# A change to a kernel

A Trainium2 kernel in raw Bass. Each change is traced through the code before it is run; then its result is given, and at the end why.

## The inputs

From the reference program:

~~~python
D_MODEL = 1024
BATCH = 1
SEQ = 512
DEPTH = 1
GRID_W = 64
CTX_LEN = 256
CHUNK = 128
RET_HEADS = 4
RET_DK = 128
RET_DV = 128
ML_HEADS = 4
ML_DH = 128
RET_W = RET_HEADS * RET_DK
RET_VW = RET_HEADS * RET_DV
ML_W = ML_HEADS * ML_DH
N_ML_GATES = 4 * ML_HEADS
FFN_HIDDEN = -((-8 * D_MODEL) // (3 * 256)) * 256
ROPE_BASE = 10000.0
EPS = 1e-6
IN_WIDTHS = (RET_W, RET_W, RET_VW, RET_VW, ML_W, ML_W, ML_W, ML_W, N_ML_GATES, D_MODEL, D_MODEL)
IN_COLS = sum(IN_WIDTHS)
DEPTH_2 = 4
N_MIXERS = 3
N_A = (DEPTH_2 + 2) // 3
N_B = (DEPTH_2 + 1) // 3
N_C = DEPTH_2 // 3
NORM_EPS = 1e-6
Q_BLOCK = 128
NEG_INF = -1e30
MOD_GAIN = 0.5
A_HEADS = 8
A_Q_RANK = 512
A_KV_RANK = 256
A_NOPE = 128
A_ROPE = 64
A_VDIM = 128
A_WIDTH = A_HEADS * A_VDIM
A_IN = A_Q_RANK + A_KV_RANK + A_ROPE + A_WIDTH
B_HEADS = 16
B_KV_HEADS = 4
B_GROUP = B_HEADS // B_KV_HEADS
B_HDIM = 64
B_WINDOW = 128
B_BLOCK = 128
B_WIDTH = B_HEADS * B_HDIM
B_KVW = B_KV_HEADS * B_HDIM
C_WIDTH = D_MODEL
def setup_inputs(seed=0):
    out = dict(first_inputs(seed))
    for name, value in second_inputs(seed + 1).items():
        if name != "x":
            out[name + "_2"] = value
    return out
def setup_inputs(seed=0):
    import zlib
    import numpy as np
    out = dict(_drawn_inputs(seed))
    spreads = {}
    factors = {'norm1_gain': 5.105,
     'norm2_gain': 8.0,
     'g_pre_2': 7.23,
     'g_post_2': 8.0,
     'a_g_q_2': 8.0,
     'a_g_kv_2': 8.0,
     'b_sink_2': 8.0,
     'c_conv_b_2': 5.258,
     'c_f_freq_2': 8.0}
    for name, (base, spread) in spreads.items():
        noise = np.random.default_rng([zlib.crc32(name.encode()), seed]).standard_normal(out[name].shape)
        drawn = base * np.exp(spread * noise) if base else spread * noise
        out[name] = __import__('jax').numpy.asarray(drawn.astype(out[name].dtype))
    for name, factor in factors.items():
        out[name] = (out[name] * factor).astype(out[name].dtype)
    return out
~~~

## The kernel

This version passes the check below. Parts that the changes do not touch are left out, as marked.

~~~python
import math
from collections import deque
from contextlib import ExitStack
import numpy as np
import concourse.bass as bass
from concourse import mybir
F32 = mybir.dt.float32
F32R = mybir.dt.float32r
ALU = mybir.AluOpType
ACT = mybir.ActivationFunctionType
AX = mybir.AxisListType
P = 128
D = 1024
KD = 8
NC_, NX = 256, 512
T = NC_ + NX
SEGS = ((0, NC_), (NC_, T))
XSEG = ((NC_, T),)
HID = 2816
SLOT = 1024
# ... lines 21 to 27 stand in the diff
    CAT[_n] = (_at, _w)
    _at += _w
NCOLS = _at
class Signal:
    def __init__(self, sem):
        self.sem, self.n, self.at, self.counted = sem, 0, {}, False
    def up(self, *names, by=1):
        if not self.counted:
            self.n += by
            for x in names:
                self.at[x] = self.n
                if isinstance(x, Place):
                    x.by = self
        return self.sem, by
    def of(self, name):
        return self.sem, self.at[name] if self.counted else self.at.get(name, 0)
class Place:
    def __init__(self, i, prev):
        self.i, self.prev, self.by = i, prev, None
class Ring:
    def __init__(self, n):
        self.free = deque((i, None) for i in range(n))
# ... lines 50 to 61 left out
    def wait_ge(self, sem, n):
        if n > self.top.get(sem.name, 0):
            self.top[sem.name] = n
            if self.engine is not None:
                self.engine.wait_ge(sem, n)
# ... lines 67 to 73 left out
    def __init__(self, nk, rhs, src, groups, off, tok=0):
        self.nk, self.rhs, self.src, self.groups, self.off, self.tok = nk, rhs, src, groups, off, tok
        self.banks, self.blocks, self.warm = [], {}, []
def build_program(nc, I, O):
    ctx = ExitStack()
    made = [0]
    def sb(shape, dt=F32, name="t", stack=None):
        made[0] += 1
        return (stack or ctx).enter_context(nc.sbuf_tensor(f"{name}_{made[0]}", shape, dt))
# ... lines 83 to 91 left out
    def dmas(name, n=1):
        x = [Signal(sem(f"{name}{i}")) for i in range(n)]
        landed.extend(x)
        return x
    def emptied(place):
        return place.prev.by.of(place.prev) if place.prev and place.prev.by else (pe.sem, 0)
    NR, NS, AHEAD, NM, NT, NE = 3, 3, 2, 2, 6, 6
    raw = sb([P, NR, SLOT], name="raw")
# ... lines 100 to 108 left out
    cols = sb([P, NCOLS], name="cols")
# ... lines 110 to 116 left out
    TMP = sb([P, NT, T], name="tmp")
# ... lines 118 to 124 left out
    wall = I["wall"]
# ... lines 126 to 185 left out
    sC = ExitStack()
    ZT = {1: sb([P, 1024], name="z", stack=sC), 0: sb([P, 512], name="zc", stack=sC)}
    H2 = {1: [sb([P, NX], name="h2", stack=sC) for _ in range(2)], 0: [sb([P, NC_], name="h2c", stack=sC) for _ in range(2)]}
    W3 = [sb([P, 512], name="w3", stack=sC) for _ in range(2)]
    KF0 = sb([P, 4, 2, 2, 256], name="kf", stack=sC)
    UX = sb([P, 3, 2, NX], name="u", stack=sC)
# ... lines 192 to 197 stand in the diff
    QN = ((HH[:, 7, :], HL[:, 7, :]), (QN1[0][:, :], QN1[1][:, :]))
    CQP = (HH[:, 0:4, :], HL[:, 0:4, :])
    CKP = (HH[:, 4:6, :], HL[:, 4:6, :])
# ... lines 201 to 203 left out
    def col(name, i=0, n=1, p0=0, p1=P):
        a, _ = CAT[name]
        return cols[p0:p1, a + i:a + i + n]
    s_raw, s_mod, s_early = dmas("raw", NR), dmas("mod", NM), dmas("early", NE)
    s_cc, s_cols, s_cb, s_cs, s_mask, s_wd = (dmas(x)[0] for x in ("cc", "cols", "cb", "cs", "mask", "wd"))
# ... lines 209 to 225 stand in the diff
        wt["at"] += width
    def prepare():
        stage("weights", wt["made"])
        wt["made"] += 1
    def align():
        wt["at"] = -(-wt["at"] // 8) * 8
# ... lines 232 to 236 left out
        for _ in range(n):
# ... lines 238 to 240 left out
        while key not in summed:
            pump()
    def mod_group(key, j0, c0, bias, both):
# ... lines 244 to 248 left out
        def end():
# ... lines 250 to 268 left out
    def spread(main, extra):
        n, at = len(main), 0
        for i, f in enumerate(main):
# ... lines 272 to 275 left out
            at = to
    idle_before = {2: 14, 11: 22, 12: 22, 13: 22, ("lat", 0, 0): 12, ("lat", 3, 0): 12, "out": 9, "head": 10,
                   ("tile", True, 0): 17, ("tile", False, 0): 14, ("tile", False, 1): 7}
    def tile_stages(nk, rhs, src, groups, evac, off=0, tok=0, pumps=1, warm=()):
        g = Tile(nk, rhs, src, groups, off, tok)
        g.warm = warm
        def step(k):
# ... lines 283 to 290 left out
    def wide_stages(n, nk, rhs, src, groups, evac, off=0, warm=()):
        gs = [Tile(nk, rhs, src, groups, off) for _ in range(n)]
        gs[0].warm = warm
        def step(k):
# ... lines 295 to 398 left out
    def ret_stages(h):
        box = {}
        def step(t):
# ... lines 402 to 471 left out
    def ml_stages(h):
# ... lines 473 to 479 left out
        def step(n):
# ... lines 481 to 555 left out
        for _ in range(2):
# ... lines 557 to 586 left out
    for half in range(2):
# ... lines 588 to 634 left out
        src = [(dve, ("o", l, k)) for k in range(KD)]
# ... lines 636 to 685 left out
        def transpose(self, u, c):
            n = min(2, len(u["keys"]) - 2 * c)
            b, p = banks.claim(4 + self.nt % 2), self.ptr.take()
            self.nt += 1
            stage("turn", u, c, n, b, p)
            banks.drop(b)
            if 2 * c + n == len(u["keys"]):
                tmps.drop(u["t", 0], u["t", 1])
            self.multiply()
            self.chunk = (u, c, n, p)
# ... lines 696 to 780 left out
        free = [(dve, ("half", l, 6)), *att_free]
# ... lines 782 to 847 left out
    def swa(l, tx, hfree, att_free):
# ... lines 849 to 854 left out
        free = list(att_free)
# ... lines 856 to 881 left out
        def attend_tile(tile):
            for q0 in (2, 4, 0):
                bx = {}
                for i in range(2):
# ... lines 886 to 889 left out
                    end = q0 == 0 and i == 1
                    att.push({"l": l, "kind": "swa", "h": tile, "qt": qt, "i": i, "keys": keys, "box": bx, "done": i == 1, "q0": q0, "n": 2,
                              "pair": tile // 4, "vcol": tile // 2 % 2 * P, "scale": 0.125, "f0": 256, "w": P * len(keys),
                              "cols": (NC_ + b0 * P, NC_ + (b1 + 1) * P, (b0 + 1 - j) * P), "grp": tile // 2, "segs": SEGS,
                              "free": [b2["q2", tile]] + ([b2["kg", tile // 2]] if tile % 2 else []) if end else [],
# ... lines 895 to 914 left out
    SEG = {1: (NC_, NX), 0: (0, NC_)}
    TAB = {1: HHf[:, 0:4096], 0: HHf[:, 4096:5120]}
# ... lines 917 to 924 left out
    def table(name, seg, g, k, c0, c1):
        n = SEG[seg][1]
        h = n // 2
        nk, width, base = (h // P, n, 0) if name == "fwd" else (n // P, h, 2 * (h // P) * n)
        at = base + (g * nk + k) * width
        return TAB[seg][:, at + c0:at + c1]
# ... lines 931 to 939 stand in the diff
            stage("net_in", a, b, z, bk)
            tmps.drop(z)
            i, j = tmps.take(), tmps.take()
            stage("sine", a, 1, bk, n, i, j)
# ... lines 944 to 983 left out
        def spectra(m, following):
            seg = 1 - m // 4
            n = SEG[seg][1]
            nt = n // P
# ... lines 988 to 1028 left out
        def convolve(m):
            seg, q = 1 - m // 4, m % 4
            a, n = SEG[seg]
            nt, h = n // P, n // 2
# ... lines 1033 to 1088 left out
        ahead = all_spectra()
        def stream(ms):
            for m in ms:
                while m not in spec:
                    yield
# ... lines 1094 to 1099 stand in the diff
                    lines.remove(x)
# ... lines 1101 to 1107 stand in the diff
                    for _ in range(2):
                        slot_free[wt["made"]] = tab_end
                        prepare()
                    slot_free[wt["made"]] = tab_end
            n += 1
        assert not more
        tO = []
        for k in range(8):
            tO.append([(dve, ("z_out", m, k % 2)) for m in range(8) if m % 4 == k // 2])
        return layer_out(l, tO, [(dve, ("z_out", 3, 1)), (dve, ("z_out", 7, 1))], SEGS)
    start_free = [(dve, ("ffn", 1, 7)), (pe, last_tile["ffn", 1])]
    def tail(l):
        return [(dve, ("xn", l, 7)), (pool, ("xn", l, 5))]
    tX, hfree = mla(0, 0, tX, (pe, last_tile["ffn", 1]), True, start_free)
# ... lines 1122 to 1128 stand in the diff
    def wait_all(w, *marks):
        for m in marks:
            if m is None:
                continue
            if isinstance(m, Place):
                w.wait_ge(*emptied(m))
            elif isinstance(m, tuple) and isinstance(m[0], Signal):
                w.wait_ge(*m[0].of(m[1]))
            else:
                wait_all(w, *m)
# ... lines 1139 to 1142 left out
    def tensor_program(e, w):
# ... lines 1144 to 1172 left out
        def weights_at(g, k, width=1):
            m, c = g.blocks[k]
            if m in plain:
                w.wait_ge(*s_raw[m % NR].of(m))
# ... lines 1177 to 1346 left out
        def net_2(a, n, j, bk):
            w.wait_ge(*act.of(("sine", a, 1)))
            w.wait_ge(*emptied(bk))
            e.matmul(ps[0:64, bk.i, 0:n], FW[:, 1, :], TMP[0:64, j.i, 0:n], start=True, stop=True).then_inc(*pe.up(("net", a, 2), j))
        def filter_(m, half, k, nt, bk, t, p, free):
            seg = 1 - m // 4
            w.wait_ge(*s_w3[p.i].of(m))
            w.wait_ge(*act.of(("net", SEG[seg][0])))
            w.wait_ge(*emptied(bk))
            x = e.matmul(ps[:, bk.i, :], H2[seg][half][:, k * P:k * P + P], W3[p.i][:, :], start=True, stop=True)
            x.then_inc(*pe.up(("filter", m, half, k), *([p] if half and k == nt - 1 else [])))
        def tab(m, half, b, g, bk, nt):
            w.wait_ge(*dve.of(("filt", m, half, nt - 1)))
            kr_ = kr_of(m)
            for k in range(nt):
                par, k2 = k // (nt // 2), k % (nt // 2)
# ... lines 1363 to 1368 left out
            x.then_inc(*pe.up(("tab", m, half, b), *[("w", i) for i in ends.get((g, nt - 1), [])]))
        def z_turn(m, o, k, n, bk, sl, seg):
            h = n // 2
            w.wait_ge(*dve.of(("fold", m, o)))
            w.wait_ge(*pool.of(("fold", m, o)))
# ... lines 1374 to 1378 left out
            x.then_inc(*pe.up(("zt", m, o, k), *(sl if k == n // 256 - 1 else [])))
        def forward(m, o, f, seg, bk):
            n = SEG[seg][1]
# ... lines 1382 to 1387 stand in the diff
                    z = 512 * k + 256 * g
                    x = e.matmul(ps[:, bk.i, 256 * g:256 * g + 256], table("fwd", seg, g, k, f * P, f * P + P), ZT[seg][:, z:z + 256],
                                 start=k == 0, stop=k == nk - 1)
            x.then_inc(*pe.up(("fwd", m, o, f)))
        def inverse(m, o, f, seg, ib):
            n = SEG[seg][1]
            h, nt = n // 2, n // P
            w.wait_ge(*dve.of(("y", m, o, f)))
            w.wait_ge(*s_tab[2 * seg + 1].of(("inv", seg)))
# ... lines 1397 to 1405 left out
            x.then_inc(*pe.up(("inv", m, o, f)))
# ... lines 1407 to 1413 left out
    def scalar_program(e, w):
        A = e.activation
        def begin():
            e.dma_start(CC[:, 0:16], I["cc1"]).then_inc(*s_cc.up("cc", by=16))
            e.dma_start(cols[:, :], I["cols"]).then_inc(*s_cols.up("cols", by=16))
            for k in range(KD):
                e.dma_start(F[:, k, :], I["x1"][k]).then_inc(*s_x[k].up("x", by=16))
            for m in range(NR):
                e.dma_start(raw[:, m, :], wall[m]).then_inc(*s_raw[m].up(m, by=16))
            w.wait_ge(*pool.of("ones"))
            A(onesr[:, :], ones[:, :], ACT.Copy)
            A(zeror[:, :], ones[:, :], ACT.Copy, scale=0.0).then_inc(*act.up("zeror"))
# ... lines 1426 to 1435 left out
        def rstd(rid, a, b, width, cs, bk, R, summed_):
# ... lines 1437 to 1443 left out
            A(TMP[:, R.i, a:b], TMP[:, R.i, a:b], ACT.Exp, scale=-0.5).then_inc(*act.up(("rstd", rid)))
        def norm_a(gen, k, src, segs, A_, B_, coef, off, R, rname, hfree, t):
            wait_all(w, hfree, coef)
            for s, (a, b) in enumerate(segs):
                w.wait_ge(*dve.of(("na", gen, k, s)))
                A(HH[:, k, a - off:b - off], TMP[:, t.i, a:b], ACT.Identity, bias=B_[s][:, k:k + 1]).then_inc(*act.up(("hh", gen, k, s)))
# ... lines 1450 to 1467 left out
        def split(g, b, src, hi, lo, scale, name, place, extra=None):
# ... lines 1469 to 1479 left out
        def decay(h):
# ... lines 1481 to 1560 left out
        def merge_split(c, g):
            wait_all(w, (dve, ("merge", c)), (pe, g))
            A(HH[:, c, 0:NX], F[:, c, 0:NX], ACT.Copy, scale=0.5).then_inc(*act.up(("Hm", c)))
# ... lines 1564 to 1566 left out
        def ffn_split(half, jj, t):
# ... lines 1568 to 1570 left out
            A(HB[0][:, jj, :], TMP[:, t.i, 0:NX], ACT.Copy).then_inc(*act.up(("hid", half, jj)))
        def setup2(t):
            wait_all(w, (pe, last_tile["ffn", 1]))
            w.wait_ge(*pool.of("ident"))
            A(identr[:, :], ident[:, :], ACT.Copy).then_inc(*act.up("identr"))
            w.wait_ge(*s_ptmp[t.i].of("amask"))
            A(MSK2[:, :], TMP[:, t.i, 0:384], ACT.Copy).then_inc(*act.up("setup2", t))
        def cq(l, c, g, free):
            wait_all(w, (pe, g), free)
            for i, ((a, b), p) in enumerate(zip(g.groups, g.banks)):
                A(CQ[:, c, a:b], ps[:, p.i, 0:b - a], ACT.Copy).then_inc(*act.up(*([("cq", l, c)] if b == T else []), p))
# ... lines 1582 to 1586 left out
        def raw_copy(g, b, src, dst, name):
            wait_all(w, (pe, g), cq_free[name[1]])
            A(dst, src, ACT.Copy).then_inc(*act.up(name, b))
        def silu(l, c, g, t):
            wait_all(w, (pe, g))
            for i, (p, x) in enumerate(zip(g.banks, t)):
                wait_all(w, x)
                n = g.groups[i][1] - g.groups[i][0]
                A(TMP[:, x.i, 0:n], ps[:, p.i, 0:n], ACT.Tanh, scale=0.5).then_inc(*act.up(("sg", l, c, i)))
        def half(l, k, a, hlast):
            wait_all(w, hlast, (act, ("krc", l)) if k == 6 else None, (dve, ("kr", l) if k == 6 else ("latent", l, k)))
            A(HH[:, k, a:T], CQ[:, k, a:T], ACT.Copy).then_inc(*act.up(("half", l, k)))
        def exp(u, s, bk, sm, t):
# ... lines 1600 to 1605 left out
            if u["kind"] == "swa":
                A(S_[:, 3:4], NSINK[:, 2 * h + s:2 * h + s + 1], ACT.Exp, scale=-1.0, bias=S_[:, 1:2]).then_inc(*act.up(("es", l, h, qt, s)))
        def turn(u, c, n, b, p):
            wait_all(w, (pe, ("turn", u["l"], u["h"], u["qt"], c)), p, u["ptfree"])
            A(PT[0][:, p.i, 0:256 * n], ps[:, b.i, 0:256 * n], ACT.Copy).then_inc(*act.up(("pt", u["l"], u["h"], u["qt"], c)))
        def o_split(l, k, a, b, src, att_end):
            wait_all(w, src, att_end)
            A(HH[:, k, a:b], F[:, k, a:b], ACT.Copy).then_inc(*act.up(("o", l, k)))
        def out_take(l, k, a, b, g, ja, j, att_end):
            wait_all(w, (pe, g), (dve, ("o", l, k)))
            for (c0, c1), p in zip(g.groups, g.banks):
                A(F[:, k, c0:c1], ps[:, p.i, 0:c1 - c0], ACT.Copy).then_inc(*act.up(("oc", l, k, c0), p))
# ... lines 1618 to 1622 left out
        def sine(a, n_, bk, n, i, j):
            w.wait_ge(*dve.of(("sine", a, n_)))
            A(TMP[0:64, j.i, 0:n], TMP[0:64, i.i, 0:n], ACT.Sin).then_inc(*act.up(("sine", a, n_), i))
        def net_split(a, n, j, free):
# ... lines 1627 to 1633 stand in the diff
            wait_all(w, (pe, g), t)
            for (a, b), p in zip(g.groups, g.banks):
# ... lines 1636 to 1643 stand in the diff
            if half_ == 0:
                x = A(out, src, ACT.Copy, scale=0.5 / SEG[seg][1])
# ... lines 1646 to 1651 stand in the diff
        do = {"begin": begin, "square": square, "rstd": rstd, "norm_a": norm_a, "weights": weights, "coef1": coef1, "cond2s": cond2s,
              "split": split, "rope": rope, "rope_split": rope_split, "decay": decay, "r_weigh": r_weigh, "r_out": r_out,
              "head_sq": head_sq, "ret_gate": ret_gate, "gates": gates, "ml_logf": ml_logf, "ml_cols": ml_cols, "ml_max": ml_max,
# ... lines 1655 to 1661 stand in the diff
    def vector_program(e, w):
        TT, TS, STT = e.tensor_tensor, e.tensor_scalar, e.scalar_tensor_tensor
        def modulate(buf, c, both, junk_free, last):
# ... lines 1665 to 1672 left out
        def begin():
# ... lines 1674 to 1676 left out
            TS(CC[:, 16:32], CC[:, 16:32], 0.5, None, ALU.mult).then_inc(*dve.up("cc"))
            for n in range(4):
# ... lines 1679 to 1683 left out
                TS(c, t, 0.5, None, ALU.mult).then_inc(*dve.up(("cb1", n), *([t_cb[n % 2]] if n > 1 else [])))
# ... lines 1685 to 1701 left out
        def cond2s(n, t):
# ... lines 1703 to 1707 left out
            TS(c, x, 0.5, None, ALU.mult).then_inc(*dve.up(("cb2", n), t))
        def coef1():
            w.wait_ge(*s_cols.of("cols"))
# ... lines 1711 to 1713 left out
            TT(MODC[:, 0:8], pb[:, :, 1], cols[:, ba:ba + 8], ALU.add).then_inc(*dve.up("sh1", b_shift))
            w.wait_ge(*dve.of(("early", 15)))
            TT(MODX[:, 8:16], MODX[:, 8:16], cols[:, ba + 8:ba + 16], ALU.add)
            TT(MODC[:, 8:16], MODC[:, 8:16], cols[:, ba + 8:ba + 16], ALU.add).then_inc(*dve.up("sc1"))
            w.wait_ge(*dve.of("sc1"))
            STT(COEF[:, 0:8], MODX[:, 8:16], 1.0, col("g1", 0, 8), ALU.add, ALU.mult)
            STT(COEF[:, 8:16], MODC[:, 8:16], 1.0, col("g1", 0, 8), ALU.add, ALU.mult).then_inc(*dve.up("coef1"))
            w.wait_ge(*dve.of("coef1"))
            w.wait_ge(*act.of("lg2"))
            STT(LG, col("decay", 0, 8), 0.0, LGT, ALU.min, ALU.subtract).then_inc(*dve.up("lg"))
# ... lines 1724 to 1740 left out
        def split(g, b, src, hi, lo, scale, name, place, extra=None):
# ... lines 1742 to 1762 left out
        def decay(h):
# ... lines 1764 to 1987 left out
        def weights_of(u, s, sm, t):
# ... lines 1989 to 1997 left out
            TS(TMP[:, t.i, 0:u["w"]], TMP[:, t.i, 0:u["w"]], S_[:, 2:3], None, ALU.mult).then_inc(*dve.up(("prob", l, h, qt, s), sm))
# ... lines 1999 to 2016 left out
        def sine(a, n_, bk, n, i, j):
            y, k = TMP[0:64, i.i, 0:n], TMP[0:64, j.i, 0:n]
            wait_all(w, (pe, ("net", a, n_)), i, j)
            TS(y, ps[0:64, bk.i, 0:n], col("f_b1" if n_ == 1 else "f_b2", p1=64), col("f_freq", p1=64), ALU.add, ALU.mult).then_inc(*dve.up(("s0", a, n_), bk))
            w.wait_ge(*dve.of(("s0", a, n_)))
            TS(k, y, 1.0 / (2 * math.pi), 12582912.0, ALU.mult, ALU.add).then_inc(*dve.up(("s1", a, n_)))
            w.wait_ge(*dve.of(("s1", a, n_)))
            TS(k, k, -12582912.0, None, ALU.add).then_inc(*dve.up(("s2", a, n_)))
# ... lines 2025 to 2028 left out
            TS(y, y, 3.1415925, -3.1415925, ALU.min, ALU.max).then_inc(*dve.up(("sine", a, n_)))
        def conv3(c, g, t):
            cw, _ = CAT["conv_w"]
            for (a, b), p in zip(g.groups, g.banks):
                n, tm, pb = b - a, TMP[:, t.i, a:b], ps[:, p.i, :]
                w.wait_ge(*act.of(("cv", c, a)))
                STT(tm[:, 1:n], pb[:, 0:n - 1], cols[:, cw + c:cw + c + 1], tm[:, 1:n], ALU.mult, ALU.add).then_inc(*dve.up(("cw", c, a)))
                w.wait_ge(*dve.of(("cw", c, a)))
                x = STT(tm[:, 0:n - 1], pb[:, 1:n], cols[:, cw + 48 + c:cw + 49 + c], tm[:, 0:n - 1], ALU.mult, ALU.add)
                x.then_inc(*dve.up(("conv3", c), p))
        def filter_(m, half_, k, nt, bk, t, p, free):
            w.wait_ge(*act.of(("dec", m, half_, k)))
            w.wait_ge(*pe.of(("filter", m, half_, k)))
            wait_all(w, free)
            dec = TMP[:, t.i, 0:256].rearrange("p (o c) -> p o c", o=1).broadcast_to([P, 2, 256])
            x = TT(kr_of(m)[:, 512 * k:512 * k + 512].rearrange("p (o c) -> p o c", o=2), ps[:, bk.i, :].rearrange("p (o c) -> p o c", o=2), dec, ALU.mult)
            x.then_inc(*dve.up(("filt", m, half_, k), bk, t))
        def kf(m, half_, b, nt, seg, bk, kf_, place, t, free):
            w.wait_ge(*act.of(("ke", m, half_, b)))
            w.wait_ge(*pe.of(("tab", m, half_, b)))
            wait_all(w, place, free)
# ... lines 2050 to 2058 stand in the diff
            wait_all(w, sl, (s_u[s.i + 3 * (n == NC_)], ("in", s)) if o == 0 else (dve, ("conv", m, 0, 0)))
            for g in range(2):
                x = TT(fold_at(n, sl, 0)[:, h * g:h * g + h], u[:, 0:h], u[:, h:n][:, ::-1], (ALU.add, ALU.subtract)[g])
            x.then_inc(*dve.up(("fold", m, o)))
        def spectrum(m, o, f, seg, bk, i, j, kf_, tkf, done):
            k2 = kf_[:, f, o, :, :]
            pb = ps[:, bk.i, :].rearrange("p (a b) -> p a b", a=2)
            m1, m2, y = TMP[:, i.i, 0:512], TMP[:, j.i, 0:512], YR[seg][f % 2]
            wait_all(w, (pe, ("fwd", m, o, f)), tkf, i, j)
            TT(m2.rearrange("p (a b) -> p a b", a=2), pb[:, ::-1, :], k2, ALU.mult).then_inc(*dve.up(("sp2", m, o, f)))
            TT(m1.rearrange("p (a b) -> p a b", a=2), pb, k2, ALU.mult).then_inc(*dve.up(("sp1", m, o, f), bk, *([done] if done else [])))
            if f > 1:
                w.wait_ge(*pe.of(("inv", m, o, f - 2)))
# ... lines 2072 to 2075 left out
        def conv_out(m, o, n, seg, q, s0, gs, ib):
            h, nt = n // 2, n // P
            w.wait_ge(*pe.of(("inv", m, o, nt - 1)))
            w.wait_ge(*pool.of(("fold", m, o)))
            w.wait_ge(*dve.of(("fold", m, o)))
# ... lines 2081 to 2101 left out
        do = {"begin": begin, "early": early, "mod": mod, "modsum": modsum, "cond2s": cond2s, "coef1": coef1, "norm_a": norm_a,
              "norm_b": norm_b, "weights": weights, "split": split, "rope": rope, "rope_split": rope_split,
              "decay": decay, "r_score": r_score, "r_weigh": r_weigh, "r_value": r_value, "head_scale": head_scale, "ret_gate": ret_gate,
              "ml_logf": ml_logf, "ml_scan": ml_scan, "ml_cols": ml_cols, "m_score": m_score, "m_weigh": m_weigh, "m_value": m_value,
              "m_out": m_out, "ml_gate": ml_gate, "y_split": y_split, "merge": merge, "merge_split": merge_split, "residual1": residual1,
# ... lines 2107 to 2113 stand in the diff
                do[kind](*args)
    def pool_program(e, w):
        def begin():
# ... lines 2117 to 2120 left out
            e.dma_start(cb[:, :, :], I["cb1"]).then_inc(*s_cb.up("cb1", by=16))
            for n in range(1, NE, 2):
                e.dma_start(EARLY[:, n, :], I["wmod"][n // 2]).then_inc(*s_early[n].up(("early", n), by=16))
# ... lines 2124 to 2126 left out
        def early(k):
            n = 2 * k + 1 + NE
            if n < 2 * KD:
                w.wait_ge(*dve.of(("early", n - NE)))
                e.dma_start(EARLY[:, n % NE, :], I["wmod"][n // 2]).then_inc(*s_early[n % NE].up(("early", n), by=16))
        def cond2(j):
            w.wait_ge(*dve.of(("mod", j)))
            e.dma_start(cb[:, :, :], I["cb2"]).then_inc(*s_cb.up("cb2", by=16))
        def decay(h):
            if h:
                w.wait_ge(*dve.of(("rw", h - 1, 5)))
            e.dma_start(WDS[:, :], I["rel"]).then_inc(*s_wd.up(h, by=16))
        def ctx_in():
            w.wait_ge(*dve.of(("Hm", 7)))
            for k in range(KD):
                e.dma_start(F[:, k, 0:NC_], I["ctx2"][k]).then_inc(*s_ctx.up("ctx", by=16))
        def residual1(c, g, b, t):
            wait_all(w, t)
            e.dma_start(TMP[:, t.i, 0:NX], I["x1"][c, :, NC_:T]).then_inc(*s_ptmp[t.i].up(("x0", c), by=16))
        def setup2(t):
            wait_all(w, t)
            e.dma_start(TMP[:, t.i, 0:384], I["amask"]).then_inc(*s_ptmp[t.i].up("amask", by=16))
        def park(l, k, src):
            wait_all(w, src)
            e.dma_start(xpark[:, k, :], F[:, k, :]).then_inc(*s_park.up(("park", l), by=16))
# ... lines 2152 to 2154 left out
                w.wait_ge(*dve.of(("xs", l, k)))
                e.tensor_tensor(F[:, k, a:b], F[:, k, a:b], XB[:, k, a:b], ALU.add).then_inc(*pool.up(("xn", l, k)))
# ... lines 2157 to 2162 stand in the diff
        def fold(m, o, n, s, sl):
            h = n // 2
            u = US[int(n == NX)][s.i][:, 1, :]
# ... lines 2166 to 2168 left out
            x.then_inc(*pool.up(("fold", m, o)))
# ... lines 2170 to 2174 left out
    def sync_program(e, w):
        def begin():
            for n in range(0, 2 * KD, 2):
                if n >= NE:
                    w.wait_ge(*pe.of(("shift", (n - NE) // 2)))
                e.dma_start(EARLY[:, n % NE, :], I["wm0"][n // 2]).then_inc(*s_early[n % NE].up(("early", n), by=16))
        def coef1():
            w.wait_ge(*dve.of(("early", 15)))
            e.dma_start(CS[:, :, :], I["rope1"]).then_inc(*s_cs.up("cs", by=16))
            e.dma_start(MASK[:, :], I["mask"]).then_inc(*s_mask.up("mask", by=16))
# ... lines 2185 to 2191 stand in the diff
        def setup2(t):
            wait_all(w, (pe, last_tile["ffn", 1]))
            e.dma_start(CS2[:, :, :], I["rope2"]).then_inc(*s_cs2.up("cs2", by=16))
        def out_take(l, k, a, b, g, ja, j, att_end):
            wait_all(w, (s_park, ("park", l)), att_end)
            e.dma_start(XB[:, k, a:b], xpark[:, k, a:b]).then_inc(*s_x[k].up(("xb", l), by=16))
        def out_add(l, k, a, b, segs, R, final):
            if final:
                w.wait_ge(*(pool if k in (1, 3, 5) else dve).of(("xn", l, k)))
                e.dma_start(O["out"][k], F[:, k, NC_:T]).then_inc(*s_out.up("out", by=16))
        def net_in(a, b, z, bk):
            wait_all(w, z)
            e.dma_start(TMP[0:33, z.i, 0:b - a], I["zt"][:, a:b]).then_inc(*s_tmp[z.i].up(("z", a), by=16))
        def w3_in(m, p, free):
            c0 = 256 * (m % 4)
            wait_all(w, p, free)
            for i in range(2):
                e.dma_start(W3[p.i][64 * i:64 * i + 64, :].rearrange("p (o c) -> p o c", o=2), I["w3"][:, 2 * i:2 * i + 2, c0:c0 + 256]).then_inc(
                    *s_w3[p.i].up(m, by=16))
            e.dma_start(DEL[p.i][:, :], I["delta"][:, c0:c0 + 256]).then_inc(*s_del[p.i].up(m, by=16))
        def u_in(seg, i, q, s, free):
            a, n = SEG[seg]
            wait_all(w, s, free)
            for c in range(2):
                t = 8 * i + 2 * q + c
                w.wait_ge(*s_up[up_slot[t]].of(("up", t)))
# ... lines 2218 to 2226 stand in the diff
            if kind in do:
                do[kind](*args)
        w.wait_ge(*s_out.of("out"))
# ... lines 2230 to 2251 left out
def constants():
# ... lines 2253 to 2258 left out
    def angles(n_tok, n_freq, step, per):
# ... lines 2260 to 2262 left out
        inv = np.float32(10000.0) ** (-np.arange(0, n_freq * step, step, dtype=np.float32) / np.float32(per))
        ang = np.concatenate([r[:, None] * inv, c[:, None] * inv], -1).T
        return np.cos(ang), np.sin(ang)
    def table(cs, reps):
        c, s = cs
        return np.stack([np.concatenate([c, c] * reps, 0), np.concatenate([-s, s] * reps, 0)], 1)
# ... lines 2269 to 2275 stand in the diff
def weight_blocks(w, nk, tiles):
    k = w.reshape(nk, P, -1)
    return [k[:, :, c:c + P] for c in tiles]
def wide_blocks(w, nk, tiles):
    k = w.reshape(nk, P, -1)
    first = np.stack([k[:, :, c:c + P] for c in tiles[:3]], 1).reshape(-1, P, P)
    return [first] + weight_blocks(w, nk, tiles[3:])
def pack(groups):
    b = np.concatenate([np.concatenate(g, 0) for g in groups], 0)
    pad = -len(b) % 8
    if pad:
        b = np.concatenate([b, np.zeros((pad, P, P), b.dtype)], 0)
    return b.reshape(-1, 8, P, P).transpose(0, 2, 1, 3).reshape(-1, P, SLOT)
def tok_blocks(w, nk, c0, width):
    k = w.reshape(nk, P, -1)[:, :, c0:c0 + width * P]
    return [k.reshape(nk, P, width, P).transpose(0, 2, 1, 3).reshape(nk * width, P, P)]
# ... lines 2292 to 2313 left out
    for half in range(2):
# ... lines 2315 to 2317 left out
def col_array(inp):
    a = np.zeros((P, NCOLS), np.float32)
    def put(name, v, p0=0):
        o, w = CAT[name]
        v = np.asarray(v)
        a[p0:p0 + v.shape[0], o:o + v.shape[1]] = v
    def feat(v):
        return v.reshape(-1, P).T
# ... lines 2326 to 2338 left out
    put("f_b2", inp["c_f_b2_2"].reshape(64, 1))
    put("f_freq", inp["c_f_freq_2"].reshape(64, 1))
    gb = inp["mlstm_gate_bias"].reshape(4, 4)
    for j in range(4):
        put("gate_b", gb[j].reshape(4, 1), 32 * j)
# ... lines 2344 to 2352 stand in the diff
    x1 = np.concatenate([inp["ctx"][0], inp["x"][0]], 0).T.reshape(KD, P, T)
    def rows(a, b):
        return np.broadcast_to(np.stack([a.reshape(-1), b.reshape(-1)])[None], (P, 2, D))
    m = {"x1": x1, "cols": col_array(inp), "cb1": rows(inp["c"], inp["c_ctx"]), "cb2": rows(inp["c_2"], inp["c_ctx_2"]),
         "ctx2": inp["ctx_2"][0].T.reshape(KD, P, NC_)}
# ... lines 2358 to 2369 left out
def second_block_slots(inp):
# ... lines 2371 to 2390 left out
    def swa():
# ... lines 2392 to 2407 left out
                g += v(2)
        out.append(pack(g))
        out.append(pack([weight_blocks(inp["b_w_out_2"][0], KD, range(0, D, P))]))
# ... lines 2411 to 2425 stand in the diff
    hyena()
    mla(1)
    return out
def plain_table(n):
    t = np.arange(n, dtype=np.float64)[:, None]
# ... lines 2431 to 2450 stand in the diff
    f = np.float32
    t = np.linspace(0.0, 1.0, n, dtype=f)[:, None]
    w = f(2.0 * math.pi / n) * np.arange(n, dtype=f)[:, None]
    bands = np.linspace(1e-4, 15, 16, dtype=f)[None, :]
    return np.concatenate([t, np.cos(bands * w), -np.sin(bands * w)], -1).T
# ... lines 2456 to 2466 left out
~~~

## The check

Each version is built for the chip and then run in the instruction-level simulator with its race detector on. The run must end, and the outputs must be finite and agree with the reference within bounds. A version can fail by a data race, a semaphore race, a deadlock, NaN or inf, wrong values, a read of memory that it has not written, or a refusal by the build. The simulator fills memory that was never written with NaN and refuses most reads of bytes that still belong to an earlier tile.

## Change 1, to the kernel above

~~~diff
--- before.py
+++ after.py
@@ -21,7 +21,7 @@
 NEG = -1e30
 COLS = [("b_ada", 48), ("g1", 8), ("g2", 8), ("gf", 8), ("b_mod", 96), ("g_pre", 32), ("g_post", 32),
         ("gq", 8), ("gkv", 4), ("conv_w", 72), ("conv_b", 24), ("fbias", 16), ("f_b1", 1), ("f_b2", 1),
-        ("f_freq", 1), ("gate_b", 1), ("decay", 8), ("sink", 16), ("tcol", 6), ("sig", 4)]
+        ("f_freq", 1), ("gate_b", 1), ("decay", 8), ("sink", 16), ("tcol", 6), ("sig", 2)]
 CAT = {}
 _at = 0
 for _n, _w in COLS:
@@ -192,6 +192,8 @@
     YC = sb([P, 512], name="yc", stack=sC)
     DEL = [sb([P, 256], name="del", stack=sC) for _ in range(2)]
     FW = sb([64, 2, 64], name="fw", stack=sC)
+    TC = sb([P, 6], name="tc", stack=sC)
+    SG = sb([P, 4], name="sg", stack=sC)
     sC.close()
     sX.close()
     sH.close()
@@ -209,17 +211,22 @@
     s_x, s_tmp, s_ptmp = dmas("x", KD), dmas("tmp", NT), dmas("ptmp", NT)
     s_ctx, s_park, s_cs2, s_out, s_fw = (dmas(x)[0] for x in ("ctx", "park", "cs2", "out", "fw"))
     s_up, s_u = dmas("upark", NT), dmas("u", 6)
-    s_w3, s_del, s_tab = dmas("w3", 2), dmas("del", 2), dmas("tab", 4)
+    s_w3, s_del, s_tab, s_tc = dmas("w3", 2), dmas("del", 2), dmas("tab", 4), dmas("times")[0]
     order = []
     banks, tmps = Ring(8), Ring(NT)
     mring, smr = Ring(NM), Ring(8)
     def stage(kind, *args):
         order.append((kind, args))
-    wt = {"made": 0, "at": 0, "end": {}, "cap": wall.shape[0]}
+    tiles = [*range(220), *(("blocks", 220, x) for x in (0, 8, 16)), ("long", 0), *(("blocks", 220, x) for x in (28, 40, 56)), ("long", 1),
+             *(("blocks", 220, x) for x in (64, 80))]
+    for x in (0, 1, 0, 1, 0, 1, 0):
+        tiles += [("long", 0), ("long", 1)] if x else [("short",)]
+    tiles += range(248, wall.shape[0])
+    wt = {"made": 0, "at": 0, "end": {}, "cap": len(tiles) - 1}
     plain, slot_free, last_h = set(), {}, []
     def block(tile, k, width=1):
         m = wt["at"] // 8
-        while wt["made"] <= min(m + AHEAD, wt["cap"], wall.shape[0] - 1):
+        while wt["made"] <= min(m + AHEAD, wt["cap"]):
             prepare()
         tile.blocks[k] = (m, (wt["at"] % 8) * P)
         wt["end"][m] = (tile, k)
@@ -931,9 +938,8 @@
     def hyena(l, tx, hfree, att_free):
         tH = layer_in(l, tx, hfree)
         stage("fw_in", att_free)
-        w0 = wt["at"] // 8
-        plain.update((w0 + 27, w0 + 31, *range(w0 + 34, w0 + 44)))
-        wt["cap"] = w0 + 43
+        plain.update(i for i, x in enumerate(tiles) if isinstance(x, tuple) and x[0] != "blocks")
+        wt["cap"] = max(plain)
         def network(a, b, free):
             n = b - a
             z, bk = tmps.take(), banks.take()
@@ -1094,6 +1100,10 @@
                 yield from convolve(m)
         lines = [stream(range(4)), stream(range(4, 8))]
         n, more = 0, True
+        for _ in range(4):
+            next(ahead)
+        stage("tables_fill", 1)
+        stage("tables_fill", 0)
         while lines:
             for x in list(lines):
                 if next(x, 1) == 1:
@@ -1101,7 +1111,7 @@
             for _ in range(2 if n % 3 == 0 else 1):
                 if more and next(ahead, 1) == 1:
                     more = False
-                    wt["cap"] = wall.shape[0]
+                    wt["cap"] = len(tiles) - 1
                     align()
                     m = wt["at"] // 8
                     tab_end = [(pe, ("tab", x, 1, b)) for x, b in ((3, 1), (7, 0))]
@@ -1122,7 +1132,7 @@
     tX, hfree = swa(1, tX, hfree, tail(0))
     tX, hfree = hyena(2, tX, hfree, tail(1))
     tX, hfree = mla(3, 1, tX, hfree, False, tail(2))
-    assert wt["made"] == wall.shape[0], (wt["made"], wt["at"])
+    assert wt["made"] == len(tiles), (wt["made"], wt["at"])
     ends = {}
     for m, (g, k) in wt["end"].items():
         ends.setdefault((g, k), []).append(m)
@@ -1382,6 +1392,7 @@
             nk = n // 256
             w.wait_ge(*act.of(("z", m, o, nk - 1)))
             w.wait_ge(*s_tab[2 * seg].of(("fwd", seg)))
+            w.wait_ge(*act.of(("tables", seg)))
             w.wait_ge(*emptied(bk))
             for g in range(2):
                 for k in range(nk):
@@ -1627,7 +1638,9 @@
             wait_all(w, (act, ("sine", a, 2)), free)
             for half in range(2):
                 for r in range(2):
-                    x = A(H2[int(a > 0)][half][64 * r:64 * r + 64, 0:n], TMP[0:64, j.i, 0:n], ACT.Copy, scale=1.0 - 2.0 * half * (1 - r))
+                    for odd in range(2):
+                        x = A(H2[int(a > 0)][half][64 * r:64 * r + 64, odd * (n // 2):(odd + 1) * (n // 2)], TMP[0:64, j.i, odd:n:2],
+                              ACT.Copy, scale=1.0 - 2.0 * half * (1 - r))
             x.then_inc(*act.up(("net", a), j))
         def conv3(c, g, t):
             cw, _ = CAT["conv_w"]
@@ -1636,8 +1649,8 @@
                 A(TMP[:, t.i, a:b], ps[:, p.i, 0:b - a], ACT.Identity, scale=cols[:, cw + 24 + c:cw + 25 + c],
                   bias=col("conv_b", c)).then_inc(*act.up(("cv", c, a)))
         def filter_(m, half_, k, nt, bk, t, p, free):
-            wait_all(w, (s_del[p.i], m), t)
-            A(TMP[:, t.i, 0:256], DEL[p.i][:, :], ACT.Exp, scale=col("tcol", (2 if m < 4 else 0) + k)).then_inc(*act.up(("dec", m, half_, k)))
+            wait_all(w, (s_del[p.i], m), (s_tc, "tc"), t)
+            A(TMP[:, t.i, 0:256], DEL[p.i][:, :], ACT.Exp, scale=TC[:, (2 if m < 4 else 0) + k:(3 if m < 4 else 1) + k]).then_inc(*act.up(("dec", m, half_, k)))
         def kf(m, half_, b, nt, seg, bk, kf_, place, t, free):
             wait_all(w, (pe, ("tab", m, half_, b)), t)
             out, src = TMP[:, t.i, 0:512], ps[:, bk[0].i, :]
@@ -1646,6 +1659,22 @@
             else:
                 x = A(out, src, ACT.Identity, scale=col("sig", 1 - seg))
             x.then_inc(*act.up(("ke", m, half_, b)))
+        def tables_fill(seg):
+            n = SEG[seg][1]
+            h = n // 2
+            w.wait_ge(*dve.of("signs"))
+            for name, nk, nb in (("fwd", h // P, 1), ("inv", 1, h // P)):
+                w.wait_ge(*s_tab[2 * seg + (name == "inv")].of((name, seg)))
+                for g in range(2):
+                    for k in range(nk if name == "fwd" else nb):
+                        for odd in range(2):
+                            if name == "fwd":
+                                dst, src = table(name, seg, g, k, h, n), table(name, seg, 1 - g, k, 0, h)
+                            else:
+                                dst, src = table(name, seg, g, k + nb, 0, h), table(name, seg, 1 - g, k, 0, h)
+                            i = int((g == 1) != (odd == 0))
+                            x = A(dst[:, odd:h:2], src[:, odd:h:2], ACT.Identity, scale=SG[:, i:i + 1])
+            x.then_inc(*act.up(("tables", seg)))
         def z_turn(m, o, k, n, bk, sl, seg):
             w.wait_ge(*pe.of(("zt", m, o, k)))
             A(ZT[seg][:, 512 * k:512 * k + 512], ps[:, bk.i, :], ACT.Copy).then_inc(*act.up(("z", m, o, k), bk))
@@ -1655,7 +1684,7 @@
               "m_score": m_score, "m_weigh": m_weigh, "m_den": m_den, "ml_gate": ml_gate, "y_split": y_split, "merge": merge,
               "merge_split": merge_split, "ffn_gate": ffn_gate, "ffn_split": ffn_split, "setup2": setup2, "cq": cq, "rope_raw": rope_raw,
               "raw_copy": raw_copy, "silu": silu, "half": half, "exp": exp, "turn": turn, "o_split": o_split, "out_take": out_take,
-              "sine": sine, "net_split": net_split, "conv3": conv3, "filter": filter_, "kf": kf, "z_turn": z_turn}
+              "sine": sine, "net_split": net_split, "conv3": conv3, "filter": filter_, "kf": kf, "tables_fill": tables_fill, "z_turn": z_turn}
         for kind, args in order:
             if kind in do:
                 do[kind](*args)
@@ -2050,9 +2079,14 @@
             even = TMP[:, t.i, 0:512].rearrange("p (o c) -> p o c", o=2)
             odd = ps[:, bk[1].i, :].rearrange("p (o c) -> p o c", o=2)
             for i, sign in enumerate((1.0, -1.0)):
-                c = col("sig", 1 - seg + 2 * i) if half_ else sign * 0.5 / SEG[seg][1]
+                c = (SG[:, 3 - seg:4 - seg] if i else col("sig", 1 - seg)) if half_ else sign * 0.5 / SEG[seg][1]
                 x = STT(kf_[:, b + i * (nt // 2), :, half_, :], odd, c, even, ALU.mult, ALU.add)
             x.then_inc(*dve.up(("kf", m, half_, b), *bk, t))
+        def fw_in(free):
+            wait_all(w, free)
+            for i in range(2):
+                TS(SG[:, i:i + 1], col("sig"), (1 - 2 * i) * 2.0 * NX, None, ALU.mult)
+            TS(SG[:, 2:4], col("sig", 0, 2), -1.0, None, ALU.mult).then_inc(*dve.up("signs"))
         def fold(m, o, n, s, sl):
             h = n // 2
             u = US[int(n == NX)][s.i][:, 0, :]
@@ -2107,7 +2141,7 @@
               "coef2": coef2, "ffn_gate": ffn_gate, "ffn_split": ffn_split, "ffn_out": ffn_out, "final_gain": final_gain, "setup2": setup2,
               "coef_in": coef_in, "coef_out": coef_out, "o_split": o_split, "out_take": out_take, "out_add": out_add, "rope_raw": rope_raw,
               "latent": latent, "silu": silu, "half": half, "score": score, "weights_of": weights_of, "turn": turn, "take": take,
-              "sine": sine, "conv3": conv3, "filter": filter_, "kf": kf, "fold": fold,
+              "sine": sine, "conv3": conv3, "filter": filter_, "kf": kf, "fw_in": fw_in, "fold": fold,
               "spectrum": spectrum, "conv_out": conv_out, "z_out": z_out}
         for kind, args in order:
             if kind in do:
@@ -2157,6 +2191,14 @@
         def fw_in(free):
             wait_all(w, free)
             e.dma_start(FW[:, :, :], I["fw"]).then_inc(*s_fw.up("fw", by=16))
+            t0, _ = CAT["tcol"]
+            for a, b in SEGS:
+                nt, at = (b - a) // P, a // P
+                for k in range(nt):
+                    odd, k2 = k // (nt // 2), k % (nt // 2)
+                    for r in range(2):
+                        c = t0 + at + 2 * k2 + r
+                        e.dma_start(TC[64 * r:64 * r + 64, at + k:at + k + 1], I["cols"][odd:P:2, c:c + 1]).then_inc(*s_tc.up("tc", by=16))
         def conv3_park(c, t):
             w.wait_ge(*dve.of(("conv3", c)))
             e.dma_start(upark[c], TMP[:, t.i, :]).then_inc(*s_up[t.i].up(t, ("up", c), by=16))
@@ -2185,7 +2227,27 @@
         def weights(m):
             if m >= NR:
                 w.wait_ge(*(pe.of(("w", m - NR)) if m - NR in plain else wlo.of(m - NR)))
-                e.dma_start(raw[:, m % NR, :], wall[m]).then_inc(*s_raw[m % NR].up(m, by=16))
+                for dst, src in tile_parts(m):
+                    e.dma_start(dst, src).then_inc(*s_raw[m % NR].up(m, by=16))
+        def tile_parts(m):
+            out, s = raw[:, m % NR, :], tiles[m]
+            if isinstance(s, int):
+                return [(out, wall[s])]
+            if s[0] == "blocks":
+                t, c = s[1] + s[2] // 8, s[2] % 8 * P
+                return [(out[:, 0:SLOT - c], wall[t][:, c:SLOT])] + ([(out[:, SLOT - c:SLOT], wall[t + 1][:, 0:c])] if c else [])
+            parts = []
+            for odd in range(2):
+                for r in range(2):
+                    for i in range(2):
+                        if s[0] == "long":
+                            dst = out[64 * r:64 * r + 64, :].rearrange("p (b k f) -> p b k f", b=2, k=4)[:, :, 2 * odd + i, :]
+                            src = wall[232 + 2 * s[1] + i][odd:P:2, 512 * r:512 * r + 256].rearrange("p (b f) -> p b f", b=2)
+                        else:
+                            dst = out[64 * r:64 * r + 64, (2 * i + odd) * P:(2 * i + odd + 1) * P]
+                            src = wall[244][odd:P:2, 512 * i + 256 * r:512 * i + 256 * r + P]
+                        parts.append((dst, src))
+            return parts
         def mod(j, c, slot, both):
             wait_all(w, slot)
             e.dma_start(mraw[:, slot.i, :], I["wmod"][j - 8]).then_inc(*s_mod[slot.i].up(j, by=16))
@@ -2218,9 +2280,13 @@
                 e.dma_start(US[seg][s.i][:, c, :], upark[t, :, a:a + n]).then_inc(*s_u[s.i + 3 * (1 - seg)].up(("in", s), by=16))
         def tables_in(seg):
             wait_all(w, last_h)
-            half = SEG[seg][1] ** 2 // P
-            for i, name in enumerate(("fwd", "inv")):
-                e.dma_start(TAB[seg][:, half * i:half * i + half], I[f"{name}{seg}"]).then_inc(*s_tab[2 * seg + i].up((name, seg), by=16))
+            n = SEG[seg][1]
+            h, nk = n // 2, n // 256
+            fwd, inv = TAB[seg][:, 0:2 * nk * n], TAB[seg][:, 2 * nk * n:4 * nk * n]
+            e.dma_start(fwd.rearrange("p (g f) -> p g f", f=n)[:, :, 0:h], I[f"fwd{seg}"].rearrange("p (g f) -> p g f", f=n)[:, :, 0:h]).then_inc(
+                *s_tab[2 * seg].up(("fwd", seg), by=16))
+            e.dma_start(inv.rearrange("p (g f) -> p g f", g=2)[:, :, 0:nk * h], I[f"inv{seg}"].rearrange("p (g f) -> p g f", g=2)[:, :, 0:nk * h]).then_inc(
+                *s_tab[2 * seg + 1].up(("inv", seg), by=16))
         do = {"begin": begin, "coef1": coef1, "weights": weights, "mod": mod, "setup2": setup2, "out_take": out_take, "out_add": out_add,
               "net_in": net_in, "w3_in": w3_in, "u_in": u_in, "tables_in": tables_in}
         for kind, args in order:
@@ -2269,7 +2335,7 @@
     f = np.float32
     return {"rel": rel.astype(f), "mask": mask.astype(f), "rope1": table(angles(NX, 32, 1, 32), 1).astype(f),
             **half_tables(1, NX), **half_tables(0, NC_),
-            "zt": np.concatenate([network_inputs(n)[:, times(n)] for n in (NC_, NX)], 1).astype(f),
+            "zt": np.concatenate([network_inputs(NC_), network_inputs(NX)], 1).astype(f),
             "delta": np.broadcast_to(np.abs(np.linspace(math.log(1e-2) / 1.5, math.log(1e-2) / 0.3, D, dtype=f))[None], (P, D)).astype(f),
             "rope2": table(angles(NX, 16, 2, 32), 2).astype(f),
             "amask": np.concatenate([np.where(m < p, NEG, 0), 0 * (m + p), np.where(m > p, NEG, 0)], 1).astype(f)}
@@ -2344,9 +2410,9 @@
     put("decay", np.broadcast_to(inp["ret_decay_logit"].reshape(1, 8), (P, 8)))
     put("sink", np.broadcast_to(inp["b_sink_2"].reshape(1, 16), (P, 16)))
     t = np.concatenate([np.linspace(0, 1, NC_, dtype=np.float32), np.linspace(0, 1, NX, dtype=np.float32)])
-    put("tcol", -feat(np.concatenate([t[a:b][times(b - a)] for a, b in SEGS])))
+    put("tcol", -feat(t))
     sign = 1.0 - 2.0 * (np.arange(P) % 2)[:, None]
-    put("sig", np.concatenate([sign / (2 * NX), sign / (2 * NC_), -sign / (2 * NX), -sign / (2 * NC_)], 1))
+    put("sig", np.concatenate([sign / (2 * NX), sign / (2 * NC_)], 1))
     return a
 def layout(inp):
     f = np.asarray
@@ -2411,15 +2477,18 @@
     def hyena():
         w = inp["c_w_in_2"][0]
         out.append(pack([wide_blocks(w, KD, range(0, 3072, P))]))
-        tabs = {n: [filter_table(x, n) for x in plain_table(n)] for n in (NX, NC_)}
-        g = []
+        tabs = [[x for a in plain_table(n) for x in tok_blocks(a, n // P, 0, n // P)[0].reshape(n // P, n // P, P, P)]
+                for n in (NX, NC_)]
+        g, step = [], 0
         for c in range(8):
             g.append(weight_blocks(w, KD, [3072 + P * c]))
-            if c in (2, 5):
-                g.append([tabs[NX][c // 5]])
+            for _ in range(1 if c < 4 else 2):
+                if step % 6 > 1:
+                    g.append([tabs[0][4 * (step // 6) + step % 6 - 2]])
+                step += 1
         out.append(pack(g))
-        for n in (NC_, NX, NC_, NX, NC_, NX, NC_):
-            out.append(pack([[x for x in tabs[n]]]))
+        out.extend([pack([[x] for x in tabs[0]])] * 3)
+        out.extend([pack([[x] for x in tabs[1]])] * 4)
         out.append(pack([weight_blocks(inp["c_w_out_2"][0], KD, range(0, D, P))]))
     mla(0)
     swa()
@@ -2431,20 +2500,12 @@
     f = np.arange(n, dtype=np.float64)[None, :]
     a = np.pi * (((2 * f + 1) * t) % (4 * n)) / (2 * n)
     return np.cos(a).astype(np.float32), np.sin(a).astype(np.float32)
-def times(n):
-    return np.concatenate([np.arange(0, n, 2), np.arange(1, n, 2)])
-def freqs(n):
-    return np.concatenate([np.arange(n // 2), n - 1 - np.arange(n // 2)])
-def filter_table(x, n):
-    h = n // 2
-    b = x[times(n)][:, :h].reshape(2, h // P, P, h // P, P)
-    return b.transpose(3, 0, 1, 2, 4).reshape(-1, P, P)
 def half_tables(seg, n):
     t = np.arange(n // 2, dtype=np.float64)[:, None]
     f = np.arange(n, dtype=np.float64)[None, :]
     a = np.pi * (((2 * f + 1) * (2 * t + 1)) % (8 * n)) / (4 * n)
     s = np.sin(a) * (1 - 2 * (f % 2))
-    x = np.stack([np.cos(a) + s, np.cos(a) - s])[:, :, freqs(n)].astype(np.float32)
+    x = np.stack([np.cos(a) + s, np.cos(a) - s]).astype(np.float32)
     by_t, by_f = x.reshape(-1, P, n), x.transpose(0, 2, 1).reshape(-1, P, n // 2)
     return {f"{k}{seg}": v.transpose(1, 0, 2).reshape(P, -1) for k, v in (("fwd", by_t), ("inv", by_f))}
 def network_inputs(n):
~~~

### Trace

1. The hunks in order.
 - COLS: "sig" goes from 4 columns to 2.
 - SBUF: `TC` [128,6] and `SG` [128,4] join stack sC.
 - Semaphore `s_tc`. A list `tiles` now maps weight tile number to source, and `cap` becomes len(tiles)-1.
 - hyena: `plain` and `cap` come from `tiles`; four `next(ahead)` calls and two `tables_fill` stages go before the loop.
 - PE `forward` gains a wait on `("tables", seg)`.
 - Scalar: `net_split` de-interleaves; `filter_` scales by TC; `tables_fill` is new.
 - Vector: `kf` uses SG; `fw_in` is new and writes SG.
 - Pool: `fw_in` gains 12 DMAs into TC.
 - Sync: `weights` issues the parts from `tile_parts`; `tables_in` loads half tables.
 - Host: zt, tcol and the tables are in natural order; the wall packing changes.

2. Wall packing in `hyena()`. `tok_blocks` returns a one-element list, so `[0]` is a (16,P,P) array and the reshape to (4,4,P,P) is legal. tabs[0] holds eight (4,P,P) items: cos for time tiles 0..3, then sin. Steps run one per c for c 0..3 and two for c 4..7.
 - Blocks: c0 0, c1 8, c2 16, table 24, c3 28, table 36, c4 40, tables 48 and 52, c5 56, c6 64, tables 72 and 76, c7 80, tables 88 and 92.
 - The total is 96 blocks, 12 wall tiles. Starts 0, 8, 16, 28, 40, 56, 64, 80 are exactly those in `tiles`.
 - From wall 220 this ends at 231. Three copies of 4 tiles give 232..243, and four short tiles give 244..247. `range(248, ...)` continues correctly.

3. Is the base 220 right? Old plain tiles were w0+27 and w0+31, with 34..43 after them. In `tiles`, long tiles sit at 223 and 227 and the rest at 230..239, so w0 = 196. The old wall had 10+10 tiles where the new one has 12+16, and len(tiles) = W-8 equals the old length, so the assert is consistent. The lines that fix 196 itself are left out; every printed number agrees with it.

4. A "blocks" part in the middle: x=28 gives t=223, c=512. Columns 0:512 come from wall[223][:,512:1024] and 512:1024 from wall[224][:,0:512], that is, blocks 28..35. For c=0 there is one part. Shapes match.

5. Long tile contents. The old block index was b*4+odd*2+k2, with row p at time 256*k2+2p+odd. New: `dst` is block b, k=2*odd+i, partitions 64r... With p=64r+p', the time is 256i+128r+2p'+odd, so time tile 2i+r, row 2p'+odd. The source `wall[232+2*s[1]+i][odd:P:2, 512*r:...+256]` holds time tile 2i+r with frequency tiles 0 and 1. Sin uses 234+i. Shapes are [64,2,128] on both sides. Short tile: dst block 2i+odd, source column 512i+256r, which is time tile r of cos/sin. Correct. The short tile leaves columns 512:1024 old; the old layout held four real blocks there plus padding, so the tab matmuls have only those four to use.

6. Does a partial load satisfy a wait? Eight parts each call `up(m, by=16)`; `at[m]` is overwritten each time, so `of(m)` is the sum after the last. The next load into the slot is issued only after `pe.of(("w", m - NR))` or `wlo`. No later increment can fill in for an earlier one, the mixing the Trainium skill's DMA page warns of where two DMAs in flight share a semaphore. The same holds for s_tc: twelve increments, one wait for 192.

7. Times. H2 column odd*(n/2)+j now takes `TMP[0:64, j.i, odd:n:2]`, time 2j+odd, as `times` did on the host. For TC, k=odd*(nt/2)+k2 and row 64r+i' need time 256k2+128r+2i'+odd, feature column at+2*k2+r, row 2i'+odd. The DMA reads precisely that. Context: at=0, k 0 and 1. Main: at=2, k 0..3, columns 2..5. `filter_` slices (2 or 0)+k to +1, one column. The sign is kept by `-feat(t)`.

8. Table mirror. Let j be a first-half frequency and f'=n-1-j. Then a' = pi(2t+1)/2 - a, so cos a' = (-1)^t sin a, sin a' = (-1)^t cos a, and the parity factor of f' is -(-1)^j. With x0 = cos a+(-1)^j sin a and x1 = cos a-(-1)^j sin a: x0' = -(-1)^(t+j) x1 and x1' = (-1)^(t+j) x0. The code takes source 1-g. g=0, odd=0 gives i=1, -sign; g=0, odd=1 gives i=0; g=1, odd=0 gives i=0; g=1, odd=1 gives i=1. All four match, the partition carrying t parity for fwd and j parity for inv, where the formula is symmetric.

9. Table addresses. seg 1: n=512, h=256, nk=2. fwd is 0:2048, inv 2048:4096, as `table` has base 2*(h//P)*n = 2048. The fwd DMA fills f 0:256 of each 512; the inv DMA fills 0:512 of each g's 1024, row tiles 0 and 1; the fill writes tiles 2 and 3. seg 0: n=256, nk=1, fwd 512 wide, inv 512 wide, ending at 1024. Every byte of TAB is written by DMA or fill.

10. Order of the fill. Scalar waits `dve.of("signs")` and both s_tab marks before writing. The DMAs were issued after `last_h`, so older HH readers precede the fill. PE `forward` waits `act.of(("tables", seg))`; the increment sits on the last Activation of a strict FIFO queue. `inverse` has no such wait, but it needs `("y", m, o, f)`, which follows `forward` of the same segment, and PE's program has already passed the wait.

11. SG values: sig column 0 is sign/1024; times ±1024 it is exactly ±sign. SG[:,2:4] is -sign/(2NX), -sign/(2NC); `SG[:, 3-seg:4-seg]` picks 2 for seg 1 and 3 for seg 0, equal to the removed columns. Vector's `kf` reads SG with no direct wait, but its wait on `("tab", ...)` lies behind PE's wait for `("filt", ...)` on dve, a higher count than "signs". That is a semaphore chain, so the same-engine stale scalar read described by the Trainium skill's VectorE page does not arise. The [P,1] F32 scalars are legal.

12. Could new stages deadlock or reorder? Old iterations n=0,1,2 advanced `ahead` 2+1+1=4 times; now four steps precede n=0, which keeps the phase of n%3. If both streams merely yielded while `m not in spec`, the order is unchanged. The body of `all_spectra` and the place of `tables_in` are left out; a `tables_in` staged much later than the fill would be the one route to a hang, and nothing printed shows it.

13. Space and reuse: TC and SG add 40 bytes beside FW, minus 8 in cols. Both writers wait `free`, as the FW load does, and their reads end before the layer's xn marks. `names` such as `times` are removed with every printed use.

14. Weighing: mapping, signs, counts and orders all close. The riskiest access is PE reading mirrored table halves that scalar writes, closed by `w.wait_ge(*act.of(("tables", seg)))`. What remains rests on the unseen base 220 and the unseen position of `tables_in`. The forecast is a pass.

Verdict before the run: it passes the check (chance of passing: 85 in 100).

### Result

The version was refused by the build.

~~~text
ValueError: Your last dimension for in_cols ap.ap=[[784, 64]] isn't contiguous! This results in O(n) DMAs for 1 element each. Fix or silence with `dma_start(..., allow_slow_non_contiguous=True)` or `with nc.allow_non_contiguous_dma(reason=...)`, which add [1, 1] padding
  line 2305, in build_program: @block_.gpsimd
  line 2307, in _: pool_program(nc.gpsimd, Gate(e))
  line 2216, in pool_program: do[kind](*args)
  line 2201, in fw_in: e.dma_start(TC[64 * r:64 * r + 64, at + k:at + k + 1], I["cols"][odd:P:2, c:c + 1]).then_inc(*s_tc.up("tc", by=16))
~~~

## Trying a fix

The build refuses a load in Pool's `fw_in`: the DRAM side `in_cols` has the pattern [[784, 64]]. The new `COLS` widths sum to 392, so `odd:P:2` steps 784 elements. `c:c + 1` is one element wide, and the printed pattern holds only that strided dimension, 64 separate elements. All 12 loads into `TC`, added by the change, have this form. A repair can use runs of adjacent columns. A half r needs time tiles r, 2+r and 4+r at either parity, so storing `tcol` on the host as 0, 2, 4, 1, 3, 5 makes them adjacent: four loads of three columns. `filter_` then indexes parity, then tile pair. This keeps `TC` at six columns. The parts in `tile_parts` and `tables_in` end in runs of at least 128 elements.

~~~diff
--- before.py
+++ after.py
@@ -1651,5 +1651,6 @@
         def filter_(m, half_, k, nt, bk, t, p, free):
             wait_all(w, (s_del[p.i], m), (s_tc, "tc"), t)
-            A(TMP[:, t.i, 0:256], DEL[p.i][:, :], ACT.Exp, scale=TC[:, (2 if m < 4 else 0) + k:(3 if m < 4 else 1) + k]).then_inc(*act.up(("dec", m, half_, k)))
+            c = 3 * (k // (nt // 2)) + k % (nt // 2) + (1 if m < 4 else 0)
+            A(TMP[:, t.i, 0:256], DEL[p.i][:, :], ACT.Exp, scale=TC[:, c:c + 1]).then_inc(*act.up(("dec", m, half_, k)))
         def kf(m, half_, b, nt, seg, bk, kf_, place, t, free):
             wait_all(w, (pe, ("tab", m, half_, b)), t)
@@ -2193,11 +2194,8 @@
             e.dma_start(FW[:, :, :], I["fw"]).then_inc(*s_fw.up("fw", by=16))
             t0, _ = CAT["tcol"]
-            for a, b in SEGS:
-                nt, at = (b - a) // P, a // P
-                for k in range(nt):
-                    odd, k2 = k // (nt // 2), k % (nt // 2)
-                    for r in range(2):
-                        c = t0 + at + 2 * k2 + r
-                        e.dma_start(TC[64 * r:64 * r + 64, at + k:at + k + 1], I["cols"][odd:P:2, c:c + 1]).then_inc(*s_tc.up("tc", by=16))
+            for odd in range(2):
+                for r in range(2):
+                    c = t0 + 3 * r
+                    e.dma_start(TC[64 * r:64 * r + 64, 3 * odd:3 * odd + 3], I["cols"][odd:P:2, c:c + 3]).then_inc(*s_tc.up("tc", by=16))
         def conv3_park(c, t):
             w.wait_ge(*dve.of(("conv3", c)))
@@ -2411,5 +2409,5 @@
     put("sink", np.broadcast_to(inp["b_sink_2"].reshape(1, 16), (P, 16)))
     t = np.concatenate([np.linspace(0, 1, NC_, dtype=np.float32), np.linspace(0, 1, NX, dtype=np.float32)])
-    put("tcol", -feat(t))
+    put("tcol", -feat(t)[:, [0, 2, 4, 1, 3, 5]])
     sign = 1.0 - 2.0 * (np.arange(P) % 2)[:, None]
     put("sig", np.concatenate([sign / (2 * NX), sign / (2 * NC_)], 1))
~~~

Each source is now 64 rows of three adjacent elements, so the refused pattern is gone. The context filter reads `TC` columns 0 and 3, the main one 1, 2, 4 and 5, each with the time of its row. The mark "tc" now counts 64, taken from the same `up` calls. Space is unchanged. The remaining risk is a fault that the early refusal hid, chiefly the order of `tables_fill` against left-out stages, or a left-out use of `tcol`. Chance of passing: 80 in 100.

The patched version passed the check.

The run confirms that the refusal is gone and that the outputs agree with the reference; the patched version was not run on a chip. The patch cures the fault: three adjacent columns per load replace single ones, and four transfers replace twelve. It gives up the natural column order of `tcol` on the host, though each column keeps natural time order. The three hunks were tested only together.

## Why change 1 failed

The deciding rule is the builder's own, stated in its message: in raw Bass, as here, a DMA whose last dimension steps by more than one element is refused unless the kernel explicitly allows it. The Trainium skill's DMA page gives the cost behind it: one descriptor per element. Before the change the host permuted the times, so `filter_` read its scale straight from `cols`, filled by one load of whole rows.

On a chip. The build refuses this version, so no program exists and nothing reaches a chip.

The trace in hindsight. Step 7 is where it went wrong. It followed the time mapping of the `TC` loads and closed with "The DMA reads precisely that". The mapping was right, but it was taken for legality, and the source pattern was never written out as step and count.

Step 6 counted the twelve increments of the same DMAs correctly and also did not look at their shape. Step 5 checked the long tiles of `tile_parts`, whose strided rows keep a contiguous last run of 128 elements. The same glance at `TC` would have shown the difference. Step 14 was wrong to leave only the unseen base 220 and the unseen position of `tables_in` as open risks, since the refused line is printed in the diff.

The recounts of wall tiles, signs, table addresses and the 40 bytes hold, and the patched version keeps those lines unchanged. It replaces the twelve loads and their count of 192 with four loads and 64. No second fault showed.

To carry over. When a change adds a DMA on a DRAM tensor, write the DRAM pattern after size-one dimensions collapse, as when one column is read over several rows. In raw Bass, if the last step is more than 1, expect a refusal unless the kernel explicitly allows the pattern, and look for a layout that makes the needed elements adjacent.
